# A change to a kernel

A Trainium2 kernel in raw Bass. Each change is traced through the code before it is run; then its result is given, and at the end why.

## The inputs

From the reference program:

~~~python
D_MODEL = 1024
BATCH = 1
SEQ = 256
DEPTH = 2
N_MIXERS = 2
N_HGRN_LAYERS = (DEPTH + 1) // 2
N_DSA_LAYERS = DEPTH // 2
HGRN_EXPAND = 128
HGRN_HEADS = D_MODEL // HGRN_EXPAND
HGRN_DK = HGRN_EXPAND
HGRN_DV = D_MODEL // HGRN_HEADS
HGRN_CHUNK = 32
ATT_HEADS = 16
ATT_HEAD_DIM = D_MODEL // ATT_HEADS
ATT_KV_HEADS = 2
ATT_GROUP = ATT_HEADS // ATT_KV_HEADS
IDX_HEADS = 8
IDX_HEAD_DIM = 64
TOPK_MAX = 256
Q_BLOCK = 128
DSA_SPLITS = (ATT_HEADS * ATT_HEAD_DIM, ATT_KV_HEADS * ATT_HEAD_DIM, ATT_KV_HEADS * ATT_HEAD_DIM,
              IDX_HEADS * IDX_HEAD_DIM, IDX_HEAD_DIM, IDX_HEADS)
DSA_IN_WIDTH = sum(DSA_SPLITS)
REL_BUCKETS = 32
REL_MAX_DIST = 128
D_FF = 2816
CONV_WIDTH = 3
EPS = 1e-6
NEG_BIG = -1e30
TINY = 1e-30
N_EVEN = (DEPTH + 1) // 2
N_ODD = DEPTH // 2
N_NORMS = 6
D_FF_2 = ((8 * D_MODEL // 3 + 127) // 128) * 128
FFN_RES = 0.5
SB_HEADS = 8
SB_HEAD_DIM = 64
SB_WIDTH = SB_HEADS * SB_HEAD_DIM
SB_BLOCK = 128
CONV_CH = D_MODEL // 2
def setup_inputs(seed=0):
    out = dict(first_inputs(seed))
    for name, value in second_inputs(seed + 1).items():
        if name != "x":
            out[name + "_2"] = value
    return out
def setup_inputs(seed=0):
    import zlib
    import numpy as np
    out = dict(_drawn_inputs(seed))
    spreads = {}
    factors = {'gla_b_gate_2': 8.0}
    for name, (base, spread) in spreads.items():
        noise = np.random.default_rng([zlib.crc32(name.encode()), seed]).standard_normal(out[name].shape)
        drawn = base * np.exp(spread * noise) if base else spread * noise
        out[name] = __import__('jax').numpy.asarray(drawn.astype(out[name].dtype))
    for name, factor in factors.items():
        out[name] = (out[name] * factor).astype(out[name].dtype)
    return out
~~~

## The kernel

This version passes the check below. Parts that the changes do not touch are left out, as marked.

~~~python
from contextlib import ExitStack
import math
import numpy as np
import concourse.bass as bass
from concourse import mybir
F32 = mybir.dt.float32
F32R = mybir.dt.float32r
BF16 = mybir.dt.bfloat16
U8 = mybir.dt.uint8
ALU = mybir.AluOpType
ACT = mybir.ActivationFunctionType
AX_X = mybir.AxisListType.X
P = 128
D = 1024
SEQ = 256
NTB = SEQ // P
NK = D // P
FF = 2816
SLAB = 256
NF = FF // SLAB
RING = 4
# ... lines 22 to 31 left out
SB_HEADS = 8
CONV_TAPS = 31
# ... lines 34 to 36 left out
CONV_CHUNKS = 4
TAPS_AHEAD, TAPS_BETWEEN = 64, 8
BUCKETS = 32
MAX_DIST = 128
LEVELS = [1, 2, 4, 8, 16, 32, 64]
DISTS = 3 * P
BIAS_ROWS = 16
WARM_STEP, WARM_HEADS = 4, 3
# ... lines 45 to 50 stand in the diff
HGRN_OUT, DSA_OUT, HYB_OUT, GLA_OUT = (2, 3, 0, 1), (0, 1, 2, 3), (0, 1, 2, 3), (1, 2, 3, 0)
FFN_SLOTS = [(2, 3, 0, 1), (0, 1, 2, 3), (2, 3, 0, 1), (0, 1, 2, 3), (2, 3, 0, 1), (1, 2, 3, 0)]
AT_BANKS = [0, 1, 6]
IDENT, CAUSAL, STRICT, TRI, ONES, ONEHOT, ZEROS = 0, 128, 256, 384, 512, 640, 1024
CONST_COLS = ZEROS + 512
# ... lines 56 to 78 left out
class Tally:
    def __init__(self):
        self.n = {}
    def __call__(self, sem, more=1):
        self.n[sem] = self.n.get(sem, 0) + more
        return self.n[sem]
class Uses:
# ... lines 86 to 93 left out
    def skip(self, slot, n):
        self.uses[slot] += n
        self.dmas[slot] += 16 * n
def build(nc, A, out):
    with ExitStack() as ctx:
# ... lines 99 to 115 left out
        arena = sb("arena", [P, 16384])
        ps = ctx.enter_context(nc.psum_tensor("ps", [P, 8, 512], F32))
# ... lines 118 to 136 left out
        def words(a, n):
            return arena[:, a:a + n]
# ... lines 139 to 182 left out
        slab_used = [sem(f"slab_used{s}") for s in range(RING)]
# ... lines 184 to 194 left out
        proj_free = [sem(f"proj_free{s}") for s in range(RING)]
# ... lines 196 to 215 left out
        sb_z, sb_min, sb_ln, sb_sp, sb_rest, sb_w, sb_pv = (
            sem("sb_z"), sem("sb_min"), sem("sb_ln"), sem("sb_sp"), sem("sb_rest"), sem("sb_w"), sem("sb_pv"))
        cv_tap, cv_turn, cv_ms, cv_std, cv_norm, cv_back, cv_silu = (
            sem("cv_tap"), sem("cv_turn"), sem("cv_ms"), sem("cv_std"), sem("cv_norm"), sem("cv_back"), sem("cv_silu"))
        stored = sem("stored")
        block = ctx.enter_context(nc.Block())
        def col_slab(w, c0, n=SLAB):
            return w[:, bass.ds(c0, n)].rearrange("(c p) n -> p c n", p=P)
        def row_slab(w, r0):
            return w[bass.ds(r0, SLAB), :].rearrange("(c p) n -> p c n", p=P)
        def raw_cols(s, a=0, n=SLAB):
            return raw[s][:, :].rearrange("p (c n) -> p c n", c=NK)[:, :, a:a + n]
# ... lines 228 to 235 left out
        hyb_in, hyb_out = A["hyb_w_in_2"][0], A["hyb_w_out_2"][0]
# ... lines 237 to 260 left out
        def hyb_views():
            return dict(
                q=words(0, 1024).rearrange("p (c t) -> p c t", t=SEQ), k_all=words(1024, 1024),
                k=words(1024, 1024).rearrange("p (c t) -> p c t", t=SEQ),
                gate=words(3072, 1024).rearrange("p (s c t) -> p s c t", s=2, t=SEQ),
# ... lines 266 to 281 left out
        def _(sp):
            ring = Uses()
            def load(slot, pieces):
                u, _ = ring.take(slot, len(pieces))
                sp.wait_ge(slab_ready[slot], u + 1)
                for dst, src in pieces:
                    sp.dma_start(dst, src).then_inc(raw_full[slot], 16)
            def load_four_columns(w, c0, n):
                with sp.Fori(0, n) as i:
                    for s in range(RING):
                        sp.wait_ge(slab_ready[s], i + (ring.uses[s] + 1))
                        sp.dma_start(raw_cols(s), col_slab(w, i * (RING * SLAB) + (c0 + s * SLAB))).then_inc(raw_full[s], 16)
                for s in range(RING):
                    ring.skip(s, n)
# ... lines 296 to 298 left out
            def load_ffn(f):
# ... lines 300 to 306 left out
                with sp.Fori(0, NF - 2) as i:
                    sp.wait_ge(slab_ready[c], i + (ring.uses[c] + 1))
                    sp.dma_start(raw_cols(c), col_slab(up, i * SLAB + 2 * SLAB)).then_inc(raw_full[c], 16)
                    sp.wait_ge(slab_ready[d], i + (ring.uses[d] + 1))
                    sp.dma_start(raw_cols(d), col_slab(up, i * SLAB + (FF + 2 * SLAB))).then_inc(raw_full[d], 16)
                    sp.wait_ge(slab_ready[a], i + (ring.uses[a] + 1))
                    sp.dma_start(raw_rows(a), row_slab(down, i * SLAB + SLAB)).then_inc(raw_full[a], 16)
# ... lines 314 to 318 left out
            for s in range(RING):
                load(s, [(raw_cols(s), col_slab(hgrn_in, D + s * SLAB))])
# ... lines 321 to 325 left out
            load_four_columns(hgrn_in, 0, 1)
            load_four_columns(hgrn_in, 2 * D, 2)
# ... lines 328 to 330 left out
            load(0, [(raw_cols(0, 0, 64), ki), (raw_cols(0, 64, 64), ki), (raw_cols(0, P, P), col_slab(dsa_in, DSA_V, P))])
            load(1, [(raw_cols(1, 0, IDX_HEADS), col_slab(dsa_in, DSA_W, IDX_HEADS))])
            load(2, [(raw_cols(2), col_slab(dsa_in, DSA_QI))])
            load(3, [(raw_cols(3), col_slab(dsa_in, DSA_QI + SLAB))])
            for s in range(RING):
                load(s, [(raw_cols(s), col_slab(dsa_in, s * SLAB))])
            k0, k1 = (dsa_in[:, DSA_K + 64 * j:DSA_K + 64 * j + 64].rearrange("(c p) n -> p c n", p=P) for j in range(2))
            load(0, [(raw_cols(0, 64 * j, 64), k) for j, k in enumerate([k0, k0, k1, k1])])
# ... lines 339 to 348 stand in the diff
            for s in range(2):
                load(s, [(raw_cols(s), col_slab(gla_in, (4 + s) * SLAB))])
            load(2, [(raw_cols(2, 0, GATE_RANK), col_slab(gla_in, 12 * SLAB, GATE_RANK))])
            for j, col0 in enumerate(GLA_REST):
                load((3 + j) % RING, [(raw_cols((3 + j) % RING), col_slab(gla_in, col0 * SLAB))])
# ... lines 354 to 360 left out
        def _(pool):
# ... lines 362 to 366 left out
            def low_one(slot):
                u, _ = ring.take(slot)
                low(slot, u)
# ... lines 370 to 397 left out
            ring.skip(1, 1)
            low_one(2)
            low_one(3)
            low_four(1)
            low_one(0)
            pool.wait_ge(bias_in, 16 * (P // BIAS_ROWS))
            dsa = dsa_views()
            for tb in range(NTB):
                pool.wait_ge(at_mask, tb + 1)
                if tb == 0:
                    pool.memset(words(14336, 1024), 0.0).then_inc(keys_zeroed, 1)
# ... lines 409 to 412 left out
                    dst = bias_x[:, g:g + 4, :] if tb else dsa["bias_0"][:, g:g + 4, :]
                    pool.tensor_tensor(dst, bias_x[:, g:g + 4, SEQ - S:SEQ],
                                       dsa["mask"][:, tb, 0:S].unsqueeze(1).broadcast_to([P, 4, S]), ALU.add).then_inc(at_bias, 1)
            for s in (1, 2, 3, 0):
# ... lines 417 to 428 stand in the diff
            ring.skip(1, 1)
            for s in (2, 3, 0, 1, 2):
                low_one(s)
            ring.skip(3, 1)
            ring.skip(0, 1)
            for s in (1, 2, 3, 0):
                low_one(s)
            for s in GLA_OUT:
                low_one(s)
            low_ffn(5)
        @block.scalar
        def _(act):
            ring, want = Uses(), Tally()
            made = [0] * RING
            def link(ins):
                ins.then_inc(act_step, 1)
                act.wait_ge(act_step, want(act_step))
            def high(slot, u, full):
                act.wait_ge(raw_full[slot], full)
                act.wait_ge(slab_used[slot], u + 1)
                act.activation(w_hi[slot][:, :], raw[slot][:, :], ACT.Copy).then_inc(hi_done[slot], 1)
            def high_one(slot, dmas=1):
                high(slot, *ring.take(slot, dmas))
# ... lines 452 to 457 left out
            def all_copied():
                for s in range(RING):
                    act.wait_ge(proj_free[s], made[s] + 1)
            def evacuate(s, dst, scale=1.0, func=ACT.Copy, bank=None):
                act.wait_ge(slab_used[s], ring.uses[s] + 1)
                ins = act.activation(dst, ps[:, 4 + s if bank is None else bank, :], func, scale=scale).then_inc(proj_free[s], 1)
                made[s] += 1
                return ins
            def preload(func, at=154):
                act.activation(small[:, at:at + 1], eps_col, func)
            def square(tb, src, half=False):
# ... lines 469 to 472 left out
                act.activation(std[:, one], ssq[:, one], ACT.Sqrt, bias=eps_col4 if half else eps_col).then_inc(rms_std, 1)
# ... lines 474 to 479 left out
            def square_product(tb, last, half):
                if tb == 0:
                    act.wait_ge(half_done, want(half_done))
                else:
                    act.wait_ge(slab_used[last], ring.uses[last] + 1)
                square(tb, ps[:, 2 * tb:2 * tb + 2, :].rearrange("p b n -> p (b n)"), half)
            def split_block(tb, groups, gains):
                before = want(turned, NK // 2) - NK // 2
                for g, gain in zip(groups, gains):
                    act.wait_ge(turned, before + (g.stop + 1) // 2)
# ... lines 490 to 492 left out
            def ffn(conv, f_conv, f, once=lambda: None):
# ... lines 494 to 498 left out
                act.wait_ge(slab_used[b_], ring.uses[b_] + 1)
# ... lines 500 to 502 left out
                def up_done(b, i):
# ... lines 504 to 507 left out
                    else:
                        act.wait_ge(slab_used[d], i + (d0 + 1))
                def start_gate(b, i, odd):
# ... lines 511 to 513 left out
                    if conv:
                        for g in range(2):
                            c = i * 2 + (row_of["ffn_conv_w"] + f_conv * 132 + 88 + g * 22 + b)
                            cb = i * 2 + (row_of["ffn_conv_b"] + f_conv * 44 + g * 22 + b)
                            ins = act.activation(ff_c[:, b, g, :], bank[:, g * SEQ:g * SEQ + SEQ], ACT.Identity,
                                                 bias=cols[:, bass.ds(cb, 1)], scale=cols[:, bass.ds(c, 1)])
# ... lines 520 to 525 left out
                def split(b, i, last):
                    act.wait_ge(gt_done[b], i + (q0 + 2))
                    if b == 0 and not last:
                        act.wait_ge(slab_used[a], i + (a0 + 1))
# ... lines 530 to 558 left out
                ring.skip(a, NF - 1)
                ring.skip(c_, NF - 2)
                ring.skip(d, NF - 2)
                high_one(b_)
                if f < len(FFNS) - 1:
                    high_one(c_, NEXT_PIECES[f])
                alone(NF - 1, True)
# ... lines 566 to 571 stand in the diff
            act.wait_ge(eps_set, 2)
            preload(ACT.Sqrt)
            for tb in range(NTB):
                square_h(tb, 0)
            preload(ACT.Sigmoid)
# ... lines 577 to 580 left out
            high_one(0)
# ... lines 582 to 584 left out
            for s in range(1, RING):
                high_one(s)
            def linear_attention(H, values, gates, groups, gains):
                for s, j in values:
                    evacuate(s, la["v"][:, j, :])
                    high_one(s)
# ... lines 591 to 594 left out
                for tb in range(NTB):
# ... lines 596 to 599 left out
                    act.activation(head_std[:, tb * H:tb * H + H], head_ssq[:, tb * H:tb * H + H], ACT.Sqrt, scale=H / D,
                                   bias=eps_col).then_inc(la_std, 1)
# ... lines 602 to 604 left out
            for s in range(RING):
                high_one(s)
                act.wait_ge(slab_used[s], ring.uses[s])
                at = slice(s * 512, s * 512 + 512)
                act.activation(la["k"][:, at], ps[:, 4 + s, :], ACT.Sigmoid, scale=-1.0)
                act.activation(la["f"][:, at], ps[:, 4 + s, :], ACT.Sigmoid).then_inc(proj_free[s], 1)
            columns(n_first, n_rows, 2)
            act.wait_ge(lb_step, 1)
            act.activation(lb_b, lb_a, ACT.Exp).then_inc(lb_step, 1)
# ... lines 614 to 676 left out
            act.wait_ge(slab_used[0], ring.uses[0] + 1)
            for j in range(2):
                half = slice(64 * j, 64 * j + 64)
                ins = act.activation(dsa["k"][half, :, j, :], ps[half, 4, :].rearrange("p (g t) -> p g t", t=SEQ), ACT.Copy,
                                     scale=-64 ** -0.5)
            ins.then_inc(proj_free[0], 1)
            made[0] += 1
            UNITS = NTB * ATT_HEADS
            def exps(n):
# ... lines 686 to 688 left out
                act.activation(logit, logit, ACT.Exp, scale=-1.0,
                               bias=dsa["att_min"][:, n:n + 1], accum_out=dsa["att_sum"][:, n:n + 1]).then_inc(at_exp, 1)
# ... lines 691 to 709 left out
            high_one(FFN_SLOTS[2][2])
# ... lines 711 to 714 left out
            for l in range(2):
                last = FFN_SLOTS[2 + 2 * l][1]
                square_product(0, last, True)
                square_h(0, updates)
                square_product(1, last, True)
# ... lines 720 to 765 stand in the diff
                            .then_inc(x_hi_done, 1)
                    preload(ACT.Sqrt)
                    act.wait_ge(cv_ms, 1)
                    act.activation(ln_std, ln_mv.rearrange("p (b s) -> p b s", s=2)[:, :, 1], ACT.Sqrt, bias=eps_col)\
                        .then_inc(cv_std, 1)
                    preload(ACT.Silu, 155)
                    for c in range(4):
                        act.wait_ge(cv_back, c // 2 + 1)
                        act.activation(hyb["cs"][:, c, :], ps[:, 6 + c // 2, c % 2 * SEQ:c % 2 * SEQ + SEQ], ACT.Silu,
                                       bias=col("conv_ln_b_2", c), scale=col("conv_ln_g_2", c)).then_inc(cv_silu, 1)
                    for c in range(4):
                        act.wait_ge(cv_silu, c + 1)
                        act.activation(x_hi[:, 4 + c, :], hyb["cs"][:, c, :], ACT.Copy).then_inc(x_hi_done, 1)
                else:
                    la = gla_views()
                    act.dma_start(w_gate[0:GATE_RANK, :], A["gla_w_gate_2"][0]).then_inc(gate_in, 16)
                    for s in range(2):
                        evacuate(s, la["v"][:, s, :], bank=s)
# ... lines 784 to 795 left out
                    act.activation(la["e"], la["e"], ACT.Ln, bias=1.0).then_inc(gate_ln, 1)
                    high_one(3)
                    act.wait_ge(gate_log, 1)
                    act.activation(la["f"], la["x"], ACT.Exp, scale=1.0 / GLA_TAU).then_inc(gate_decay, 1)
# ... lines 800 to 813 left out
        def _(dve):
            used, made, want, lows = [0] * RING, [0] * RING, Tally(), Uses()
            def all_copied():
                for s in range(RING):
                    dve.wait_ge(proj_free[s], made[s] + 1)
            def link(ins):
                ins.then_inc(dve_step, 1)
                dve.wait_ge(dve_step, want(dve_step))
            def flat(bank, n=1):
                return ps[:, bank:bank + n, :].rearrange("p b n -> p (b n)")
            def copy_product(s, at, parts=(P, 512), scale=1.0, bank=None):
                used[s] += 1
                made[s] += 1
                dve.wait_ge(slab_used[s], used[s] + 1)
                dst, src = arena[0:parts[0], at:at + parts[1]], ps[0:parts[0], 4 + s if bank is None else bank, 0:parts[1]]
                dve.tensor_scalar(dst, src, scale, None, ALU.mult).then_inc(proj_free[s], 1)
# ... lines 830 to 832 left out
            def copy_four(n, at):
                with dve.Fori(0, n) as i:
                    for s in range(RING):
                        dve.wait_ge(slab_used[s], i + (used[s] + 2))
                        dve.tensor_copy(arena[:, bass.ds(i * 2048 + (at + s * 512), 512)], ps[:, 4 + s, :]).then_inc(proj_free[s], 1)
# ... lines 838 to 846 left out
            def split_block(tb, groups, gains):
                for g, gain in zip(groups, gains):
                    if g.start % 2 == 0:
                        dve.wait_ge(x_hi_done, want(x_hi_done, 2 // (g.stop - g.start)))
                    dve.scalar_tensor_tensor(block_chunks(x_lo, tb, g), turned_chunks(tb, g), gain,
                                             block_chunks(x_hi, tb, g).bitcast(F32), ALU.mult, ALU.subtract).then_inc(x_ready, 1)
            def split_normed(tb, name, i):
                split_block(tb, EACH, [col(name, i * NK + c) for c in range(NK)])
            def scaled_block(tb):
                r = inverse_rms(tb)
                for half in range(2):
                    at = slice(half * 512, half * 512 + 512)
                    dve.tensor_scalar(xn[:, tb, at], h[:, tb, at], r, None, ALU.mult).then_inc(xn_ready, 1)
            def product_done(tb, last):
                if tb == 0:
                    dve.wait_ge(half_done, want(half_done))
                else:
                    dve.wait_ge(slab_used[last], used[last] + 1)
# ... lines 865 to 867 left out
            def gain_block(tb, last):
                product_done(tb, last)
                dve.wait_ge(rms_sq, want(rms_sq, 0) + 1)
                for half in range(2):
                    at = slice(half * 512, half * 512 + 512)
                    dve.tensor_tensor(xn[:, tb, at], flat(2 * tb + half), gain_row[:, at], ALU.mult).then_inc(y_gained, 1)
            def add_normed_block(tb):
                r = inverse_rms(tb)
                dve.wait_ge(y_gained, want(y_gained, 2))
                dve.scalar_tensor_tensor(h[:, tb, :], xn[:, tb, :], r, h[:, tb, :], ALU.mult, ALU.add).then_inc(h_ready, 1)
            def final_block(tb):
                r = inverse_rms(tb)
                dve.scalar_tensor_tensor(h[:, tb, :], h[:, tb, :], r, gain_row, ALU.mult, ALU.mult).then_inc(h_ready, 1)
# ... lines 881 to 883 left out
            def low_one(slot):
                u, _ = lows.take(slot)
                dve.wait_ge(hi_done[slot], u + 1)
                dve.tensor_tensor(w_lo[slot][:, :], raw[slot][:, :], w_hi[slot][:, :].bitcast(F32), ALU.subtract)\
                    .then_inc(slab_ready[slot], 1)
# ... lines 889 to 927 left out
            def ffn(conv, f_conv, f):
# ... lines 929 to 933 left out
                def body(i, odd, last, alone=False):
# ... lines 935 to 955 left out
                    for b in range(2):
# ... lines 957 to 960 left out
                        dve.tensor_tensor(ff_g[:, b, :], ff_s[:, b, :], up, ALU.mult).then_inc(gt_done[b], 1)
# ... lines 962 to 973 left out
                lows.skip(c_, NF - 2)
                lows.skip(d, NF - 2)
                lows.skip(a, NF - 1)
                lows.skip(b_, 1)
                if f < len(FFNS) - 1:
                    low_one(c_)
# ... lines 980 to 985 stand in the diff
                used[d] += NF - 1
            def linear_attention(la, H, dv, groups, gains, value_lows):
                q, k, qt, f = la["q"], la["k"], la["qt"], la["f"]
                scores = la["scores"]
# ... lines 990 to 1009 left out
                def next_level(n, g):
# ... lines 1011 to 1028 left out
                    dve.tensor_tensor(k_lo, k_lo, by_up, ALU.mult).then_inc(la_factors, 1)
                    if n < len(LEVELS) - 1:
                        dve.tensor_tensor(decay(n + 1, g), lower, upper, ALU.mult).then_inc(la_decay, 1)
                for g in range(2):
                    dve.tensor_tensor(group(qt, g), group(q, g), group(f, g), ALU.mult).then_inc(la_factors, 1)
                for s in value_lows:
                    low_one(s)
                for n in range(H // 2):
                    dve.wait_ge(la_scores, want(la_scores))
                    dve.tensor_tensor(by_head(scores, n), by_head(flat(n), 0),
                                      ident.unsqueeze(1).broadcast_to([P, 4, P]), ALU.mult).then_inc(la_masked, 1)
# ... lines 1040 to 1048 left out
                gate = la["gate"].rearrange("p (s n) -> p s n", n=512)
# ... lines 1050 to 1075 left out
            for s in range(RING):
                dve.sem_inc(slab_ready[s], 1)
                dve.sem_inc(slab_used[s], 1)
                dve.sem_inc(proj_free[s], 1)
# ... lines 1080 to 1139 left out
            for tb in range(NTB):
                S = (tb + 1) * P
                score = dsa["score"][:, tb, 0:S]
                for hd in range(IDX_HEADS):
# ... lines 1144 to 1147 left out
                    if hd == 0:
                        dve.tensor_scalar(score, r, w, None, ALU.mult).then_inc(ix_acc, 1)
                    else:
                        dve.wait_ge(ix_acc, tb * IDX_HEADS + hd)
                        dve.scalar_tensor_tensor(score, r, w, score, ALU.mult, ALU.add).then_inc(ix_acc, 1)
# ... lines 1153 to 1168 left out
            def logits(n):
# ... lines 1170 to 1176 left out
                bias = bias_x[:, hd, :] if tb else dsa["bias_0"][:, hd, :]
# ... lines 1178 to 1186 left out
            def normalise(tb):
# ... lines 1188 to 1191 left out
                for half in range(2):
                    inv = dsa["att_inv"][:, a + 8 * half:a + 8 * half + 8].unsqueeze(2).broadcast_to([P, 8, 64])
                    dve.tensor_tensor(xn[:, tb, half * 512:half * 512 + 512].rearrange("p (h d) -> p h d", d=64),
                                      flat(4 + half).rearrange("p (h d) -> p h d", d=64), inv, ALU.mult).then_inc(xn_ready, 1)
# ... lines 1196 to 1218 left out
            split_normed(1, "norm_g_2", 0)
            for l in range(2):
                ffn(False, 0, 2 + 2 * l)
                after_ffn(2 + 2 * l, ("norm_g_2", l * 6 + 2), True)
                if l == 0:
# ... lines 1224 to 1260 stand in the diff
                        if hd >= 4:
                            dve.wait_ge(sb_sp, hd - 3)
                        dve.tensor_scalar(hyb["l"][:, hd % 4, :], ps[:, hd % 4, 0:3 * P], SOFTPLUS_EDGE, None, ALU.min)\
                            .then_inc(sb_min, 1)
                    def stick_softplus(hd):
                        dve.wait_ge(sb_ln, hd + 1)
                        if hd >= 4:
# ... lines 1268 to 1289 stand in the diff
                        ins = dve.bn_stats(ln_stats[:, 6 * tb:6 * tb + 6], ps[:, 6 + tb, :])
                    link(ins)
                    for tb in range(NTB):
                        ins = dve.bn_aggr(ln_mv[:, 2 * tb:2 * tb + 2], ln_stats[:, 6 * tb:6 * tb + 6])
                        if tb == NTB - 1:
                            ins.then_inc(cv_ms, 1)
                    dve.wait_ge(cv_std, 1)
                    link(dve.reciprocal(ln_rstd, ln_std))
                    for tb in range(NTB):
                        dve.tensor_scalar(xn[:, tb, 0:512], ps[:, 6 + tb, :], ln_mv[:, 2 * tb:2 * tb + 1], ln_rstd[:, tb:tb + 1],
                                          ALU.subtract, ALU.mult).then_inc(cv_norm, 1)
                    for c in range(4):
                        dve.wait_ge(x_hi_done, want(x_hi_done))
                        dve.tensor_tensor(x_lo[:, 4 + c, :], hyb["cs"][:, c, :], x_hi[:, 4 + c, :].bitcast(F32), ALU.subtract)\
                            .then_inc(x_ready, 1)
                else:
                    la = gla_views()
                    lows.skip(0, 1)
# ... lines 1308 to 1314 left out
                    dve.wait_ge(slab_used[2], used[2] + 1)
# ... lines 1316 to 1340 left out
        def _(pe):
            used, made, want = [0] * RING, [0] * RING, Tally()
# ... lines 1343 to 1351 left out
            def features(s, bank, a, n, at, fresh=None):
                for k in range(NK):
                    if fresh is not None:
                        pe.wait_ge(x_ready, fresh + max(k + 1, 2 * (bank - 4) + 2))
                    ins = three(ps[0:n, bank, at:at + SEQ], weights(s, k * SLAB + a, n), acts(k), k == 0, k == NK - 1)
                return ins
            def tokens(s, bank, a, n, at, blocks=range(NTB), fresh=None):
                for tb in blocks:
                    for k in range(NK):
                        if fresh is not None:
                            pe.wait_ge(x_ready, fresh + k + 1)
# ... lines 1363 to 1365 left out
            def feature_slab(s, fresh=None):
                features(s, 4 + s, 0, P, 0, fresh)
                return features(s, 4 + s, P, P, SEQ)
            def token_slab(s):
                return tokens(s, 4 + s, 0, SLAB, 0)
            def project_four(how, n, fresh=None):
                with pe.Fori(0, n) as i:
                    for s in range(RING):
                        pe.wait_ge(slab_ready[s], i + (used[s] + 2))
                        pe.wait_ge(proj_free[s], i + (made[s] + 1))
                        (how(s) if s or fresh is None else how(s, fresh)).then_inc(slab_used[s], 1)
                for s in range(RING):
                    used[s] += n
                    made[s] += n
            def begin(s):
                pe.wait_ge(slab_ready[s], used[s] + 2)
                pe.wait_ge(proj_free[s], made[s] + 1)
                used[s] += 1
                made[s] += 1
            def project(how, s):
                begin(s)
                how(s).then_inc(slab_used[s], 1)
            def half_token_slab(s, tb, fresh=None, bank=None):
                if tb == 0:
                    begin(s)
                ins = tokens(s, 4 + s if bank is None else bank, 0, SLAB, 0, [tb], fresh)
                if tb == NTB - 1:
                    ins.then_inc(slab_used[s], 1)
            def all_copied():
                for s in range(RING):
                    pe.wait_ge(proj_free[s], made[s] + 1)
            def x_new(n=NK):
                return want(x_ready, n) - n
            def x_split(n=NK):
                pe.wait_ge(x_ready, want(x_ready, n))
            def keep_warm(n, bank=7):
                z = zeros.bitcast(BF16)
                for _ in range(n):
                    pe.matmul(ps[:, bank, :], z[:, 0:P], z[:, 0:512], start=True, stop=True, skip_group_check=True)
            def turn_block(tb):
                for c in range(NK):
                    if c % 4 == 0:
                        pe.wait_ge(xn_ready, want(xn_ready))
                    at = tb * SEQ + c % 2 * P
                    ins = pe.transpose(ps[:, 4 + c // 2, at:at + P], xn[:, tb, c * P:c * P + P], ident)
                    if c % 2 == 1:
                        ins.then_inc(turned, 1)
            def project_out(slots, need, at={}, ks=range(NK)):
                for tb in range(NTB):
                    for k in ks:
# ... lines 1416 to 1426 left out
                        if tb == NTB - 1 and kk == 1:
                            ins.then_inc(slab_used[s], 1)
                for s in slots[ks.start // 2:ks.stop // 2]:
                    used[s] += 1
            def turn_after(tb, split):
                pe.wait_ge(x_ready, split)
                turn_block(tb)
# ... lines 1434 to 1438 left out
            def ffn(f, late=False, before_end=lambda: None):
                a, b_, c_, d = FFN_SLOTS[f]
                q0 = f * NF
                x0, x1 = x_new(), x_new()
# ... lines 1443 to 1521 left out
            def linear_attention(la, H, dv, rest, first):
# ... lines 1523 to 1532 left out
                for s in range(RING):
                    pe.wait_ge(proj_free[s], copied[s] + 1)
# ... lines 1535 to 1564 left out
                for s in range(H // 4):
                    pe.wait_ge(proj_free[CROSS_BANK[H] - 4 + s], made[CROSS_BANK[H] - 4 + s] + 1)
# ... lines 1567 to 1599 left out
            x0, x1 = x_new(), x_new()
# ... lines 1601 to 1606 left out
            tokens(1, 1, 0, IDX_HEADS, 0, [1]).then_inc(slab_used[1], 1)
            features(0, 0, 0, P, 0).then_inc(slab_used[0], 1)
# ... lines 1609 to 1627 left out
            for s in range(RING):
                pe.wait_ge(proj_free[s], copied[s] + 1)
# ... lines 1630 to 1672 left out
            keep_warm(8)
# ... lines 1674 to 1684 left out
            keep_warm(WARM_NORMED)
            turn_block(0)
            ffn(2, True)
            for l in range(2):
                keep_warm(WARM_NORMED)
# ... lines 1690 to 1700 stand in the diff
                        q, k = hyb["q"][a:a + 64, c, :], hyb["k"][a:a + 64, c, :]
                        bank = ps[:, hd % 4, :]
                        if hd >= 4:
                            pe.wait_ge(sb_w, hd - 3)
                        pe.matmul(bank[:, 0:SEQ], k[:, 0:P], q, start=True, stop=False, skip_group_check=True)
                        pe.matmul(bank[:, SEQ:SEQ + P], k[:, P:SEQ], q[:, P:SEQ], start=False, stop=False, skip_group_check=True)
                        for c0 in (0, SEQ):
                            ins = pe.matmul(bank[:, c0:c0 + P], ident, const[:, STRICT:STRICT + P], start=False, stop=False,
                                            skip_group_check=True)
                        ins.then_inc(sb_z, 1)
                    def stick_rest(hd):
                        pe.wait_ge(sb_sp, hd + 1)
                        bank, sp_ = ps[:, hd % 4, :], hyb["sp"][:, hd % 4, :]
                        tri, minus = const[:, TRI:TRI + P], const[:, ONES:ONES + P]
                        pe.matmul(bank[:, 0:SEQ], tri, sp_[:, 0:SEQ], start=False, stop=False, skip_group_check=True)
                        pe.matmul(bank[:, P:SEQ], minus, sp_[:, SEQ:3 * P], start=False, stop=False, skip_group_check=True)
                        pe.matmul(bank[:, SEQ:3 * P], tri, sp_[:, SEQ:3 * P], start=False, stop=True, skip_group_check=True)\
                            .then_inc(sb_rest, 1)
                    def stick_values(hd):
                        pe.wait_ge(sb_w, hd + 1)
                        a, c = hd % 2 * 64, hd // 2
                        w = hyb["w"][:, hd % 4, :]
                        o = ps[a:a + 64, 4 + c // 2, c % 2 * SEQ:c % 2 * SEQ + SEQ]
                        v0, v1 = v_of(hyb, 0, hd, 64), v_of(hyb, 1, hd, 64)
                        pe.matmul(o[:, 0:P], v0, w[:, 0:P], start=True, stop=True, skip_group_check=True)
                        pe.matmul(o[:, P:SEQ], v0, w[:, P:SEQ], start=True, stop=False, skip_group_check=True)
                        pe.matmul(o[:, P:SEQ], v1, w[:, SEQ:3 * P], start=False, stop=True, skip_group_check=True)\
                            .then_inc(sb_pv, 1)
                    def conv_turned():
                        pe.wait_ge(cv_tap, CONV_CHUNKS * CONV_TAPS)
                        for tb in range(NTB):
# ... lines 1732 to 1753 stand in the diff
                    keep_warm(WARM_NORMED, 4)
                    pe.wait_ge(cv_norm, NTB)
                    for c in range(4):
                        for tb in range(NTB):
                            at = c % 2 * SEQ + tb * P
# ... lines 1759 to 1762 left out
                    turn_after(0, base + 6)
                else:
                    la = gla_views()
                    x0, x1 = x_new(), x_new()
                    half_token_slab(0, 0, x0, 0)
                    half_token_slab(1, 0, None, 1)
                    turn_block(1)
                    half_token_slab(0, 1, x1, 0)
                    half_token_slab(1, 1, None, 1)
                    pe.wait_ge(slab_ready[2], used[2] + 2)
                    features(2, 2, 0, GATE_RANK, 0).then_inc(slab_used[2], 1)
# ... lines 1774 to 1796 left out
def kernel(**inputs):
# ... lines 1798 to 1804 left out
    A = {name: nc.dram_tensor("in_" + name, a.shape, mybir.dt.from_np(a.dtype), kind="ExternalInput").ap()
# ... lines 1806 to 1810 left out
~~~

## The check

Each version is built for the chip and then run in the instruction-level simulator with its race detector on. The run must end, and the outputs must be finite and agree with the reference within bounds. A version can fail by a data race, a semaphore race, a deadlock, NaN or inf, wrong values, a read of memory that it has not written, or a refusal by the build. The simulator fills memory that was never written with NaN and refuses most reads of bytes that still belong to an earlier tile.

## Change 1, to the kernel above

~~~diff
--- before.py
+++ after.py
@@ -45,6 +45,8 @@
 WARM_NORMED = 8
 EACH = [slice(c, c + 1, 1) for c in range(NK)]
 PAIRS = [slice(c, c + 2, 1) for c in range(0, NK, 2)]
+HYB_IN = ((0, 4), (1, 5), (2, 6), (3, 8), (2, 0), (3, 2), (0, 7), (1, 9), (2, 1), (3, 3))
+EARLY_NEXT = (False, False, True, False, False, False)
 GLA_REST = (0, 1, 2, 3, 6, 7, 8, 9, 10, 11)
 CROSS_BANK = {HG_HEADS: 4, GLA_HEADS: 5}
 NEXT_PIECES = (3, 1, 1, 1, 1)
@@ -339,10 +341,8 @@
             load_out(dsa_out, DSA_OUT, DSA_OUT)
             load_ffn(1)
             load_ffn(2)
-            load_four_columns(hyb_in, 6 * SLAB, 1)
-            load_four_columns(hyb_in, 0, 1)
-            for s in range(2):
-                load(s, [(raw_cols(s), col_slab(hyb_in, 4 * SLAB + s * SLAB))])
+            for s, col0 in HYB_IN:
+                load(s, [(raw_cols(s), col_slab(hyb_in, col0 * SLAB))])
             load_out(hyb_out, HYB_OUT, HYB_OUT)
             load_ffn(3)
             load_ffn(4)
@@ -417,12 +417,10 @@
                 low_one(s)
             low_ffn(1)
             low_ffn(2)
-            ring.skip(0, 1)
-            ring.skip(1, 1)
-            for s in (2, 3, 0, 1):
-                low_one(s)
-            for s in range(RING):
-                ring.skip(s, 2)
+            for s, n in ((0, 3), (1, 3), (2, 1), (3, 4)):
+                ring.skip(s, n)
+            low_one(2)
+            ring.skip(2, 2)
             low_ffn(3)
             low_ffn(4)
             ring.skip(0, 1)
@@ -566,6 +564,8 @@
                 preload(ACT.Sqrt)
                 if f < len(FFNS) - 1:
                     high_one(d)
+                if EARLY_NEXT[f]:
+                    high_one(a)
             act.dma_start(ident, A["shape_const"][:, IDENT:IDENT + P]).then_inc(first_in, 16)
             p0, t, k, src = row_src[0]
             act.dma_start(rows[p0:p0 + k, t, :], src).then_inc(first_in, 16)
@@ -720,46 +720,55 @@
                 split_normed(0, "norm_g_2", l * 6 + 2)
                 square_h(1, updates)
                 split_normed(1, "norm_g_2", l * 6 + 2)
-                high_one(2)
+                if l == 1:
+                    high_one(2)
                 high_one(3)
                 fetch_gain(A["norm_g_2"][l, 3])
                 if l == 0:
                     hyb = hyb_views()
+                    def sigmoid_gate(s, half):
+                        evacuate(s, hyb["gate"][:, half, :, :].rearrange("p c t -> p (c t)"), func=ACT.Sigmoid, bank=5)
+                    def softplus_logs(pair):
+                        for hd in (2 * pair, 2 * pair + 1):
+                            act.wait_ge(sb_min, hd + 1)
+                            logs = hyb["l"][:, hd % 4, :]
+                            link(act.activation(logs, logs, ACT.Exp))
+                        for hd in (2 * pair, 2 * pair + 1):
+                            logs = hyb["l"][:, hd % 4, :]
+                            act.activation(logs, logs, ACT.Ln, bias=1.0).then_inc(sb_ln, 1)
+                    def stick_weights(pair):
+                        for hd in (2 * pair, 2 * pair + 1):
+                            act.wait_ge(sb_rest, hd + 1)
+                            if hd >= 4:
+                                act.wait_ge(sb_pv, hd - 3)
+                            act.activation(hyb["w"][:, hd % 4, :], ps[:, hd % 4, 0:3 * P], ACT.Exp).then_inc(sb_w, 1)
+                    made[2] += 1
+                    high_one(2)
+                    sigmoid_gate(3, 0)
+                    high_one(3)
+                    for s in range(2):
+                        evacuate(s, hyb["v"][:, s, :], bank=s)
+                        high_one(s)
+                    evacuate(2, words(0, 512), bank=6)
+                    high_one(2)
+                    evacuate(3, words(1024, 512), 64 ** -0.5, bank=7)
+                    high_one(3)
+                    softplus_logs(0)
+                    softplus_logs(1)
                     made[0] += 1
-                    made[1] += 1
+                    sigmoid_gate(1, 1)
+                    stick_weights(0)
                     high_one(0)
                     high_one(1)
-                    for s in (2, 3):
-                        evacuate(s, hyb["gate"][:, s - 2, :, :].rearrange("p c t -> p (c t)"), func=ACT.Sigmoid)
-                        high_one(s)
-                    for s in range(RING):
-                        evacuate(s, words(s * 512, 512), 1.0 if s < 2 else 64 ** -0.5)
-                        if s < 2:
-                            high_one(s)
-                    for pair in range(SB_HEADS // 2 + 1):
-                        if pair < SB_HEADS // 2:
-                            for hd in (2 * pair, 2 * pair + 1):
-                                act.wait_ge(sb_min, hd + 1)
-                                logs = hyb["l"][:, hd % 4, :]
-                                link(act.activation(logs, logs, ACT.Exp))
-                            for hd in (2 * pair, 2 * pair + 1):
-                                logs = hyb["l"][:, hd % 4, :]
-                                act.activation(logs, logs, ACT.Ln, bias=1.0).then_inc(sb_ln, 1)
-                        if pair < 2:
-                            evacuate(pair, hyb["v"][:, pair, :])
-                        if pair == 0:
-                            high_one(0)
-                        if pair >= 1:
-                            for hd in (2 * pair - 2, 2 * pair - 1):
-                                act.wait_ge(sb_rest, hd + 1)
-                                if hd >= 4:
-                                    act.wait_ge(sb_pv, hd - 3)
-                                act.activation(hyb["w"][:, hd % 4, :], ps[:, hd % 4, 0:3 * P], ACT.Exp).then_inc(sb_w, 1)
-                        if pair == 1:
-                            high_one(1)
-                            high_one(2)
-                        if pair == 3:
-                            high_one(3)
+                    evacuate(2, words(512, 512), bank=6)
+                    stick_weights(1)
+                    high_one(2)
+                    evacuate(3, words(1536, 512), 64 ** -0.5, bank=7)
+                    softplus_logs(2)
+                    softplus_logs(3)
+                    stick_weights(2)
+                    high_one(3)
+                    stick_weights(3)
                     act.wait_ge(sb_pv, SB_HEADS)
                     for b in range(2):
                         act.activation(x_hi[:, 2 * b:2 * b + 2, :].rearrange("p c t -> p (c t)"), ps[:, 4 + b, :], ACT.Copy)\
@@ -980,6 +989,8 @@
                 body(NF - 1, 0, True, True)
                 if f < len(FFNS) - 1:
                     low_one(d)
+                if EARLY_NEXT[f]:
+                    low_one(a)
                 used[a] += NF
                 used[b_] += 2
                 used[c_] += NF - 1
@@ -1224,37 +1235,31 @@
                     hyb = hyb_views()
                     pad = CONV_TAPS - 1
                     dve.memset(hyb["pad"][:, :, 0:pad], 0.0)
-                    made[2] += 1
-                    made[3] += 1
-                    for s in range(RING):
-                        lows.skip(s, 1)
-                    for s in range(2):
-                        used[s] += 1
-                        made[s] += 1
-                        dve.wait_ge(slab_used[s], used[s] + 1)
-                        dve.wait_ge(proj_free[2 + s], made[2 + s] + 1)
-                        dve.tensor_tensor(hyb["pad"][:, 2 * s:2 * s + 2, pad:pad + SEQ],
-                                          ps[:, 4 + s, :].rearrange("p (c t) -> p c t", t=SEQ), hyb["gate"][:, s, :, :], ALU.mult)\
-                            .then_inc(proj_free[s], 1)
-                        if s == 0:
-                            low_one(2)
-                    for s in range(2):
-                        dve.wait_ge(proj_free[s], made[s] + 1)
-                    for s in (2, 3, 0, 1, 2, 3, 0, 1):
-                        used[s] += 1
-                    for s in (0, 1, 2, 3, 0, 1):
-                        made[s] += 1
-                    taps = [(k, c) for k in range(CONV_TAPS) for c in range(CONV_CHUNKS)]
+                    lows.skip(2, 1)
+                    def gated_half(half, u_slot, gate_slot):
+                        for s in (u_slot, gate_slot):
+                            used[s] += 1
+                            made[s] += 1
+                        dve.wait_ge(slab_used[u_slot], used[u_slot] + 1)
+                        dve.wait_ge(proj_free[gate_slot], made[gate_slot] + 1)
+                        dve.tensor_tensor(hyb["pad"][:, 2 * half:2 * half + 2, pad:pad + SEQ],
+                                          ps[:, 4, :].rearrange("p (c t) -> p c t", t=SEQ), hyb["gate"][:, half, :, :], ALU.mult)\
+                            .then_inc(proj_free[u_slot], 1)
+                        dve.wait_ge(proj_free[u_slot], made[u_slot] + 1)
+                    last_tap = {}
+                    taps = [(k, 2 * half + c) for half in range(2) for k in range(CONV_TAPS) for c in range(2)]
                     def convolve(n):
                         for _ in range(n):
                             if not taps:
                                 return
                             k, c = taps.pop(0)
                             src, dst, w = hyb["pad"][:, c, k:k + SEQ], hyb["co"][:, c, :], col("conv_dw_w_2", k * 4 + c)
+                            before = last_tap.get(c)
+                            last_tap[c] = want(cv_tap)
                             if k == 0:
                                 dve.tensor_scalar(dst, src, w, col("conv_dw_b_2", c), ALU.mult, ALU.add).then_inc(cv_tap, 1)
                             else:
-                                dve.wait_ge(cv_tap, want(cv_tap))
+                                dve.wait_ge(cv_tap, before)
                                 dve.scalar_tensor_tensor(dst, src, w, dst, ALU.mult, ALU.add).then_inc(cv_tap, 1)
                     def stick_bound(hd):
                         dve.wait_ge(sb_z, hd + 1)
@@ -1268,22 +1273,52 @@
                             dve.wait_ge(sb_rest, hd - 3)
                         dve.tensor_tensor(hyb["sp"][:, hd % 4, :], ps[:, hd % 4, 0:3 * P], hyb["l"][:, hd % 4, :], ALU.max)\
                             .then_inc(sb_sp, 1)
-                    for n, s in ((4, 3), (8, 0), (10, 1)):
-                        convolve(n)
-                        low_one(s)
-                    convolve(18)
-                    for pair, (n_ln, out_slab, n_next) in enumerate([(13, None, 8), (10, 0, 5), (11, 1, 0), (6, 2, 6)]):
-                        for hd in (2 * pair, 2 * pair + 1):
-                            stick_bound(hd)
-                        convolve(n_ln)
-                        for hd in (2 * pair, 2 * pair + 1):
-                            stick_softplus(hd)
-                        if out_slab is not None:
-                            low_one(out_slab)
-                        convolve(n_next)
+                    def bounds(pair):
+                        stick_bound(2 * pair)
+                        stick_bound(2 * pair + 1)
+                    def softplus(pair):
+                        stick_softplus(2 * pair)
+                        stick_softplus(2 * pair + 1)
                     low_one(3)
+                    gated_half(0, 2, 3)
+                    convolve(3)
+                    low_one(3)
+                    convolve(2)
+                    low_one(0)
+                    low_one(1)
+                    convolve(9)
+                    low_one(2)
+                    convolve(7)
+                    bounds(0)
+                    low_one(3)
+                    convolve(6)
+                    softplus(0)
+                    convolve(5)
+                    bounds(1)
+                    convolve(12)
+                    softplus(1)
+                    for s in (0, 1):
+                        used[s] += 1
+                        made[s] += 1
+                    convolve(CONV_TAPS * 2 - (3 + 2 + 9 + 7 + 6 + 5 + 12))
+                    gated_half(1, 0, 1)
+                    low_one(0)
+                    low_one(1)
+                    convolve(16)
+                    low_one(2)
+                    bounds(2)
+                    convolve(6)
+                    bounds(3)
+                    softplus(2)
+                    convolve(6)
+                    softplus(3)
+                    low_one(3)
+                    convolve(8)
                     low_of_banks(2)
                     convolve(CONV_CHUNKS * CONV_TAPS)
+                    for s in (2, 3):
+                        used[s] += 2
+                        made[s] += 2
                     dve.wait_ge(cv_tap, CONV_CHUNKS * CONV_TAPS)
                     dve.wait_ge(cv_turn, 1)
                     for tb in range(NTB):
@@ -1690,11 +1725,20 @@
                 turn_block(0)
                 if l == 0:
                     hyb = hyb_views()
-                    keep_warm(WARM_NORMED, 0)
-                    x_new()
-                    turn_after(1, x_new(0))
-                    project_four(feature_slab, 1, x_new())
-                    project_four(feature_slab, 1)
+                    x0, x1 = x_new(), x_new()
+                    def slab_into(bank, s, fresh=None):
+                        begin(s)
+                        features(s, bank, 0, P, 0, fresh)
+                        features(s, bank, P, P, SEQ).then_inc(slab_used[s], 1)
+                    half_token_slab(0, 0, x0, 0)
+                    half_token_slab(1, 0, None, 1)
+                    turn_block(1)
+                    slab_into(4, 2, x1)
+                    slab_into(5, 3)
+                    half_token_slab(0, 1, None, 0)
+                    half_token_slab(1, 1, None, 1)
+                    slab_into(6, 2)
+                    slab_into(7, 3)
                     all_copied()
                     def stick_logits(hd):
                         a, c = hd % 2 * 64, hd // 2
@@ -1732,22 +1776,31 @@
                             for c in range(4):
                                 ins = pe.transpose(ps[:, 6 + tb, c * P:c * P + P], hyb["co"][:, c, tb * P:tb * P + P], ident)
                         ins.then_inc(cv_turn, 1)
-                    for step in range(SB_HEADS // 2 + 2):
-                        if step < SB_HEADS // 2:
-                            stick_logits(2 * step)
-                            stick_logits(2 * step + 1)
-                        if step < 2:
-                            project(token_slab, step)
-                        elif step < SB_HEADS // 2 + 1:
-                            keep_warm(WARM_STEP)
-                        if step == 2:
-                            all_copied()
-                        if 1 <= step < SB_HEADS // 2 + 1:
-                            stick_rest(2 * step - 2)
-                            stick_rest(2 * step - 1)
-                        if step >= 2:
-                            stick_values(2 * step - 4)
-                            stick_values(2 * step - 3)
+                    def heads(step, pair):
+                        step(2 * pair)
+                        step(2 * pair + 1)
+                    heads(stick_logits, 0)
+                    slab_into(4, 0)
+                    heads(stick_logits, 1)
+                    slab_into(5, 1)
+                    heads(stick_rest, 0)
+                    slab_into(6, 2)
+                    for s in range(2):
+                        pe.wait_ge(proj_free[s], made[s] + 1)
+                    heads(stick_values, 0)
+                    heads(stick_rest, 1)
+                    slab_into(7, 3)
+                    all_copied()
+                    heads(stick_logits, 2)
+                    heads(stick_values, 1)
+                    heads(stick_logits, 3)
+                    keep_warm(2 * WARM_STEP)
+                    heads(stick_rest, 2)
+                    keep_warm(WARM_STEP)
+                    heads(stick_values, 2)
+                    heads(stick_rest, 3)
+                    keep_warm(WARM_STEP)
+                    heads(stick_values, 3)
                     base = x_new(6)
                     project_out(HYB_OUT, lambda tb, k: base + k // 2 + 1, ks=range(4))
                     conv_turned()
~~~

### Trace

1. Hunks in order.
- Constants: `HYB_IN` lists (slot, column slab); `EARLY_NEXT[2]` is true.
- SP: ten single loads replace the earlier pattern; slots 0,1,2,3,2,3,0,1,2,3.
- Pool: skips (3,3,1,4), one `low_one(2)`, skip 2 on slot 2.
- ACT `ffn`: extra `high_one(a)` for f=2.
- ACT hybrid: new order; evacuations from banks 5,0,1,6,7; `made` changes.
- DVE `ffn`: extra `low_one(a)` for f=2.
- DVE hybrid: `gated_half` reads bank 4; new tap order; `last_tap`.
- DVE `convolve`: the `cv_tap` wait value changes.
- DVE schedule: new interleave, new `used`/`made` totals.
- PE head: `slab_into`, half token slabs into banks 0,1; `keep_warm(…,0)` and the `turn_after` wait go.
- PE heads: explicit order.

2. Column mapping. The old code gives slabs 0,1=q, 2,3=k, 4,5=v, 6,7=u, 8,9=gate. New: (0,4),(1,5) token slabs to `v[:,0]`,`v[:,1]`; (2,6) u with (3,8) gate for half 0; (2,0) to `words(0,512)`; (3,2) to `words(1024,512)` scaled; (0,7),(1,9) half 1; (2,1) to `words(512,512)`; (3,3) to `words(1536,512)` scaled. Heads 0-3 use c=0,1, that is slabs 0 and 2; heads 4-7 use slabs 1 and 3. The mapping agrees.

3. Ring counts. Uses including `HYB_OUT`: slot0 3, slot1 3, slot2 4, slot3 4; the old totals were 4,4,3,3.
- `FFN_SLOTS[2]=(2,3,0,1)`: a=2, c=0, d=1. The FFN handles the first use of slots 0 and 1, and now of slot 2.
- ACT highs afterwards: slot0 2, slot1 2, slot2 3, slot3 4 (one before the `if`). Totals 3,3,4,4.
- Pool: slot0 3, slot1 3, slot2 1+1+2=4, slot3 4. Pool performs slot 2's second use.
- DVE lows: slot0 FFN+2, slot1 FFN+2, slot3 4; slot2 early, skip, one, plus `low_of_banks(2)`. That function is left out; its name suggests PSUM banks rather than a slab.

4. Slot 2 on DVE resolved. If `low_of_banks` does no slab low, DVE shows early (use 1), `lows.skip(2,1)` (use 2), then `low_one(2)` after `convolve(9)` (use 3) and `low_one(2)` after `convolve(16)` (use 4). Step 3 missed the second. Total 4. Slot 3: calls before `gated_half(0)`, after `convolve(3)`, after `bounds(0)`, after `softplus(3)`: 4. Slots 0,1: two pairs each. Every use has exactly one low. In the old code the same count gives slot 2: pool, dve, dve =3, so `low_of_banks` did no slab low there either.

5. Early high. `high_one(a)` waits `slab_used[2] >= u+1` and `raw_full`. DVE `low_one(a)` takes after `lows.skip(a, NF-1)`, ACT after `ring.skip(a, NF-1)`. It sits after `high_one(d)`, which already needs the last up product. Does PE's last use of a need later ACT work? It follows `alone(NF-1, True)`, issued earlier on ACT; `b_` carries the remaining down slab. The PE lines are left out; the printed ones show no cycle.

6. `evacuate` waits `slab_used[s] >= ring.uses[s]+1`, so it must come before the next `high_one(s)`. Slot 3: high, `sigmoid_gate(3,0)`, high, evacuate, high, evacuate, high. Slot 2: early, high(use 2), evacuate, high(3), evacuate, high(out). Slot 0: evacuate, high(2), high(out). Slot 1: evacuate, high(2), `sigmoid_gate(1,1)`, high(out). All pair correctly.

7. `made`/`used`. PE begins: 2,2,3,3. ACT: slot0 evacuate+1=2, slot1 2, slot2 1+2=3, slot3 3. DVE: slot2 1+2=3, slot3 3, slot0 1+1, slot1 1+1. `proj_free` increments: slot0 ACT, DVE; slot1 ACT twice; slot2 DVE, ACT, ACT; slot3 ACT thrice. Each later increment follows PE's `begin`, which waits for the earlier one, so wait values are unambiguous. `gated_half(1,0,1)` waits for use 2 of slot 0 and increment 2 of slot 1, correct after the `(0,1)` bump.

8. Banks 4-7 after `turn_block(1)`. `slab_into(4,2,x1)`: `features` waits `x1+max(k+1,2)`, so bank 4 (chunks 0,1) is read before the write; by k=7 the wait is x1+8. DVE's split of chunk c follows `x_hi_done`, so ACT's reads are done too. Banks 5,6,7 come later on the PE, behind that wait. The tb=1 halves with `None` follow it as well.

9. Removed `turn_after(1, …)` wait. `turn_block(1)` writes banks 4-7 that the block-0 split reads. `half_token_slab(0,0,x0,0)` waits `x0+k+1` up to x0+8 first. Closed. `x_ready` tally: old `x_new()` twice, new twice. Banks 0,1 held the FFN product; `turn_block(0)` waits `xn_ready`, which follows the block-0 update reading banks 0,1. Tokens for tb=1 land in the same bank; banks 2,3 are first written by logits, after `all_copied`.

10. Second round of banks. `all_copied()` precedes `heads(stick_logits,0)`, covering banks 0,1,4,5,6,7 and q,k,v. `slab_into(4,0)`, `(5,1)`, `(6,2)`, `(7,3)` each write a bank freed there. `stick_values` pair 0 writes bank 4 after `proj_free[0]`, the DVE gating read. Pair 1: hd=2,3, c=1, bank 4 columns 256..511; no reader is active. Pair 2 writes bank 5, freed by `proj_free[1]`. `start=True` clears only bits of finished groups. Logits pair 2 follow the second `all_copied()` and `sb_w >= hd-3`. `keep_warm` bank 7 follows that `all_copied()` too.

11. Taps. Order alternates c within a half; `before` is the count of the same chunk's previous tap. Tap 3 (k=1,c=0) waits 1; the first half ends at 62; the total is 124. Before `gated_half(1)`: 44+18=62, so no half-1 tap runs early. `pad` is covered by `dve.wait_ge(proj_free[u_slot], …)` after the gating write, which completes after the earlier `memset` on the same queue. The old tally counted 120 wants; nothing later uses `want(cv_tap)`.

12. Deadlock, first part. PE `slab_into(6,2)` needs pool low of use 2, after ACT `high_one(2)`, after PE use 1. `slab_into(7,3)` needs DVE's second `low_one(3)`, after `gated_half(0)`; fine. DVE `low_one(0)` needs ACT evacuate 0, needing PE `half_token_slab(0,1)`, which precedes `slab_into(6,2)`. `low_one(2)` needs the bank-6 evacuate. `bounds(0)` needs logits; `all_copied` needs the bank-7 evacuate, free of DVE's later work.

13. Second part. ACT `softplus_logs(1)` needs `bounds(1)`, needing logits pair 1 after `slab_into(4,0)`, whose low came early. `stick_rest` 0 needs `softplus(0)`. ACT `stick_weights(0)`, then `high_one(0)`, `(1)`, evacuate bank 6 (PE `slab_into(6,2)` precedes the `proj_free[0]` wait). `gated_half(1)` needs only `sigmoid_gate(1,1)`. DVE `low_one(2)` (out) needs ACT after `stick_weights(1)`, needing rest 1, after values 0, after `gated_half(1)`; earlier on DVE. `bounds(3)` waits `sb_sp>=4`; `softplus_logs(3)` then runs without `softplus(2)`. `stick_weights(2)` waits `sb_pv>=2`. Final `low_one(3)` follows `softplus(3)` and ACT `stick_weights(2)`. No cycle.

14. PSUM readers and arena. Bank hd%4: DVE min, DVE max, PE rest, ACT exp are chained by `sb_z`, `sb_sp`, `sb_rest`, `sb_w`. `bounds(3)` rewrites `l[2..3]` after `sb_sp`. Late q,k evacuations write words 512..1023 and 1536..2047, disjoint from those heads 0-3 read. Gate half 1 is written after half 0 in its own slice. Whether v, l, w or sp alias other views is left out.

15. Weighing. Counts, banks and waits all close on printed lines. The riskiest new access is `stick_values` pair 0 writing bank 4, closed by `pe.wait_ge(proj_free[s], made[s] + 1)`; next is the early high in FFN 2, partly in omitted lines. The forecast is a pass.

Verdict before the run: it passes the check (chance of passing: 77 in 100).

### Result

The version passed the check. It also gave the right result on a Trainium2 chip.

## Why change 1 passed

A near version failed with a data race:

~~~text
RaceCondition: Single-core race (core 0)
READ(arena) without proper synchronization with prior op WRITE(arena) which is DVE instruction #887, but this READ is only synchronized with DVE instructions through #884.
Prior Instruction I-4407 : DVE TensorScalarPtr out=[dt.float32@arena_set+6912:[[16384, 128], [1, 256]]] in=[dt.float32@arena_set+5692:[[16384, 128], [1, 256]], dt.float32@cols_set+491:[[640, 128], [1, 1]], dt.float32@cols_set+615:[[640, 128], [1, 1]]] op0=AluOpType.mult reverse0=False op1=AluOpType.add reverse1=False apply_transpose=False is_tensor_scalar_addr=False is_scalar_tensor_tensor=False is_tensor_tensor_scan=False negate_second_output=False  update:S[cv_tap]++1
[cut]
~~~

From that version to this one:

~~~diff
--- before.py
+++ after.py
@@ -1247,4 +1247,5 @@
                             .then_inc(proj_free[u_slot], 1)
                         dve.wait_ge(proj_free[u_slot], made[u_slot] + 1)
+                    last_tap = {}
                     taps = [(k, 2 * half + c) for half in range(2) for k in range(CONV_TAPS) for c in range(2)]
                     def convolve(n):
@@ -1254,8 +1255,10 @@
                             k, c = taps.pop(0)
                             src, dst, w = hyb["pad"][:, c, k:k + SEQ], hyb["co"][:, c, :], col("conv_dw_w_2", k * 4 + c)
+                            before = last_tap.get(c)
+                            last_tap[c] = want(cv_tap)
                             if k == 0:
                                 dve.tensor_scalar(dst, src, w, col("conv_dw_b_2", c), ALU.mult, ALU.add).then_inc(cv_tap, 1)
                             else:
-                                dve.wait_ge(cv_tap, want(cv_tap))
+                                dve.wait_ge(cv_tap, before)
                                 dve.scalar_tensor_tensor(dst, src, w, dst, ALU.mult, ALU.add).then_inc(cv_tap, 1)
                     def stick_bound(hd):
~~~

The weakest place was the new tap order: two chunks per half, each tap reading the `hyb["co"]` chunk that its predecessor wrote on the same engine. `last_tap[c] = want(cv_tap)` counts every tap, so `dve.wait_ge(cv_tap, before)` names that chunk's previous tap.

The near version counted only taps with `k > 0`. In the earlier kernel four uncounted taps led four chunks, so tap n waited for n-4, its predecessor. With two chunks, n-2 holds through tap 62. Taps 63 and 64 add two more uncounted increments, so tap 65 waits for 61 and needs 63.

The message fits this. I-4407 is a mult/add with `is_scalar_tensor_tensor=False` that updates `cv_tap`, so it is a `k == 0` tap. The reader is cut off and is likely tap 65. #884 is likely the gating write, covered by the `proj_free[u_slot]` wait, with two `low_one` calls before #887.

The rule comes from the message and from the Trainium skill, "VectorE: DVE Perf Modes": the drain does not make a same-engine read-after-write safe. That page also measured one intervening DVE op removing the stale read, which the checker does not credit, and tap 64 intervenes. The near version on a chip: not run.

The trace in hindsight. The forecast was right. Step 11 decided it; its counts hold (44+18=62, 124, 120). Step 15 ranked bank 4 riskiest, while the near version broke at the taps.

Step 3, slot 2 "early, skip, one": DVE makes two `low_one(2)` calls after the skip, as step 4 corrected. Step 13, "needs only `sigmoid_gate(1,1)`": `gated_half` also waits on `slab_used[u_slot]`, as step 7 states.

Steps 4 (`low_of_banks`), 5 (PE `ffn`), 9 (banks 0,1, `tokens`) and 14 (view aliasing) rested on left-out lines. Step 15's claim that counts, banks and waits "all close on printed lines" is therefore false. Step 11 claimed that the `memset` completes first without a stated rule. The pass settles these doubts for the checker, and the chip run gave the right result.

To carry over. When a chain of same-engine accumulating instructions is reordered, recount each semaphore wait value against the increment number of the instruction that last wrote the same destination, especially where increments without a matching count now fall mid-sequence.
